# A change to a kernel

A Trainium2 kernel in raw Bass. Each change is traced through the code before it is run; then its result is given, and at the end why.

## The inputs

From the reference program:

~~~python
D_MODEL = 2048
BATCH = 1
SEQ = 256
DEPTH = 1
MLA_HEADS = 8
MLA_Q_RANK = 512
MLA_KV_RANK = 256
MLA_NOPE_DIM = 128
MLA_ROPE_DIM = 64
MLA_V_DIM = 128
MLA_QK_DIM = MLA_NOPE_DIM + MLA_ROPE_DIM
MLA_Q_BLOCK = 128
MOBA_HEADS = 8
MOBA_HEAD_DIM = 128
MOBA_BLOCK = 256
MOBA_TOPK = 3
MOBA_Q_CHUNK = 32
MLA_WIDTH = MLA_HEADS * MLA_V_DIM
MOBA_WIDTH = MOBA_HEADS * MOBA_HEAD_DIM
MIX_WIDTH = MLA_WIDTH + MOBA_WIDTH
IN_SPLITS = (MLA_Q_RANK, MLA_KV_RANK, MLA_ROPE_DIM, MOBA_WIDTH, MOBA_WIDTH, MOBA_WIDTH)
IN_PROJ_DIM = sum(IN_SPLITS)
FFN_DIM = 5632
ROPE_THETA = 10000.0
NORM_EPS = 1e-6
NEG_INF = -1e30
kernel_name = "hymba_mla_moba_macaron_block"
_drawn_inputs = setup_inputs
def setup_inputs(seed: int = 0) -> dict:
    key = jax.random.key(seed)
    ks = jax.random.split(key, 24)
    def w(k, fan_in, fan_out):
        return jax.random.normal(k, (DEPTH, fan_in, fan_out), jnp.float32) * fan_in ** -0.5
    def g(k, n):
        return 1.0 + 0.02 * jax.random.normal(k, (DEPTH, n), jnp.float32)
    return {
        "x": jax.random.normal(ks[0], (BATCH, SEQ, D_MODEL), jnp.float32),
        "ffn1_pre_g": g(ks[1], D_MODEL),
        "ffn1_w_gate": w(ks[2], D_MODEL, FFN_DIM),
        "ffn1_w_up": w(ks[3], D_MODEL, FFN_DIM),
        "ffn1_w_down": w(ks[4], FFN_DIM, D_MODEL),
        "ffn1_post_g": g(ks[5], D_MODEL),
        "mix_pre_g": g(ks[6], D_MODEL),
        "w_in": w(ks[7], D_MODEL, IN_PROJ_DIM),
        "mla_q_norm_g": g(ks[8], MLA_Q_RANK),
        "mla_kv_norm_g": g(ks[9], MLA_KV_RANK),
        "mla_w_uq": w(ks[10], MLA_Q_RANK, MLA_HEADS * MLA_QK_DIM),
        "mla_w_ukv": w(ks[11], MLA_KV_RANK, MLA_HEADS * (MLA_NOPE_DIM + MLA_V_DIM)),
        "mla_out_g": g(ks[12], MLA_WIDTH),
        "moba_out_g": g(ks[13], MOBA_WIDTH),
        "w_out": w(ks[14], MIX_WIDTH, D_MODEL),
        "mix_post_g": g(ks[15], D_MODEL),
        "ffn2_pre_g": g(ks[16], D_MODEL),
        "ffn2_w_gate": w(ks[17], D_MODEL, FFN_DIM),
        "ffn2_w_up": w(ks[18], D_MODEL, FFN_DIM),
        "ffn2_w_down": w(ks[19], FFN_DIM, D_MODEL),
        "ffn2_post_g": g(ks[20], D_MODEL),
    }
def setup_inputs(seed=0):
    import zlib
    import numpy as np
    out = dict(_drawn_inputs(seed))
    spreads = {}
    factors = {'ffn1_pre_g': 3.056,
     'ffn1_post_g': 4.423,
     'mla_q_norm_g': 6.387,
     'mla_kv_norm_g': 4.056,
     'mla_out_g': 22.667,
     'moba_out_g': 21.73,
     'mix_post_g': 10.629,
     'ffn2_pre_g': 19.875,
     'ffn2_post_g': 35.069}
    for name, (base, spread) in spreads.items():
        noise = np.random.default_rng([zlib.crc32(name.encode()), seed]).standard_normal(out[name].shape)
        drawn = base * np.exp(spread * noise) if base else spread * noise
        out[name] = __import__('jax').numpy.asarray(drawn.astype(out[name].dtype))
    for name, factor in factors.items():
        out[name] = (out[name] * factor).astype(out[name].dtype)
    return out
~~~

## The kernel

This version passes the check below. Parts that the changes do not touch are left out, as marked.

~~~python
from collections import namedtuple
from contextlib import ExitStack
import numpy as np
import concourse.bass as bass
from concourse import mybir
P = 128
TILES = 2
TOKENS = P * TILES
D = 2048
DC = D // P
FFN = 5632
FB = 256
N_FB = FFN // FB
FC = FFN // P
HEADS = 8
HD = 128
ROPE = 64
Q_RANK, KV_RANK = 512, 256
QC, KVC = Q_RANK // P, KV_RANK // P
BANK = 512
RAW = 4
PIECE = 2048
# ... lines 23 to 26 left out
UNITS = (N_FB - DENSE) // 2
PAIRS, D_PAIRS = 5, 3
W_CHUNKS, D_CHUNKS = 2 * PAIRS, 2 * D_PAIRS
PLAIN_CHUNKS = (DC - W_CHUNKS) // 2
OPERAND, D_OPERAND, PLAIN_WIDTH = PAIRS * BANK, D_PAIRS * BANK, PLAIN_CHUNKS * BANK
EPS = 1e-6
MASKED = -1e30
MOBA_SCALE = float(HD) ** -0.5
MLA_SCALE = float(HD + ROPE) ** -0.5
IN_BLOCKS, UQ_BLOCKS, UKV_BLOCKS, OUT_BLOCKS = 8, 4, 4, 4
LAT = KV_RANK + ROPE
UQ_WIDTH = 2 * (HD + ROPE)
GU1 = 0
DOWN1 = GU1 + 4 * N_FB
DP = 32
IN = DOWN1 + DP
UQ = IN + 4 * IN_BLOCKS
UKV = UQ + UQ_BLOCKS
OUT = UKV + UKV_BLOCKS
GU2 = OUT + 4 * OUT_BLOCKS
DOWN2 = GU2 + 4 * N_FB
PIECES = DOWN2 + DP
HALF = DP // 2
# ... lines 50 to 65 left out
G_ROWS = 4 * DC + QC + KVC
# ... lines 67 to 78 left out
def piece(first, i=0, step=0):
    return Piece(first + step * i, first % RAW, fills_before(first) + (step // RAW) * i, first % 2)
Unit = namedtuple("Unit", "u even")
FIRST, SECOND, LAST, TAIL = (Unit(n, n % 2 == 0) for n in (1, 2, UNITS, UNITS + 1))
# ... lines 83 to 89 left out
L_A, L_B, L_C, L_D = range(PLAIN)
# ... lines 91 to 105 left out
D_ORDER = (O_P1, O_P3, O_P2, O_P7, O_P5, O_P6, O_P4)
D_GROUPS = 4
D_STEPS = len(D_ORDER) * D_GROUPS
D_HALF = D_STEPS // 2
# ... lines 110 to 112 left out
DOWN_QUAD_AT = {R22: 0, R11: 1, R21: 2, R12: 3}
OP_RAW = {O_P1: R11, O_P3: R22, O_P7: R22, O_P6: R11, O_P5: R12, O_P2: R21, O_P4: R21}
DOWN_RAW = {O_P1: R11, O_P3: R22, O_P7: R22, O_P6: R11, O_P5: R12, O_P2: R21, O_P4: R21}
def build_layer(nc, x, xT_in, stream, paired, gains, post_gains, rope, out):
    ctx = ExitStack()
    with ctx:
        def sb(name, shape, dt=F32, stack=ctx):
            return stack.enter_context(nc.sbuf_tensor(name, shape, dt))
# ... lines 121 to 130 left out
        rows = sb("rows", [P, TILES, D])
        raw = sb("raw", [P, RAW + 1, PIECE])
        with ExitStack() as s:
            w_tail = sb("w_tail", [P, 4, PIECE], F32, s)
        w_hi = sb("w_hi", [P, 2, PIECE], F32R)
        w_lo = sb("w_lo", [P, 2, PIECE], F32R)
        with ExitStack() as s:
            act_hi = sb("act_hi", [P, DC, TOKENS], F32R, s)
            act_lo = sb("act_lo", [P, DC, TOKENS], F32R, s)
# ... lines 140 to 152 left out
        with ExitStack() as s:
            sb("first_hid", [P, 4, TOKENS], F32, s)
            ahead = sb("ahead", [P, RAW, PIECE], F32, s)
            a11_hi = sb("a11_hi", [P, PAIRS, P], F32R, s)
# ... lines 157 to 162 stand in the diff
        v1 = sb("v1", [P, TILES, HEADS * HD])
        heads = sb("heads", [P, TILES, D])
# ... lines 165 to 167 left out
        with ExitStack() as s:
            hid_split = sb("hid_split", [P, 2, 2, 2, TOKENS], F32R, s)
# ... lines 170 to 175 stand in the diff
        lat_hi = sb("lat_hi", [P, QC + KVC, TOKENS], F32R)
        lat_lo = sb("lat_lo", [P, QC + KVC, TOKENS], F32R)
        with ExitStack() as s:
# ... lines 179 to 213 left out
        ident = sb("ident", [P, P])
        mask = sb("mask", [P, 2 * P])
        gain = sb("gain", [P, G_ROWS])
# ... lines 217 to 222 left out
        banks = ctx.enter_context(nc.psum_tensor("banks", [P, 8, BANK], F32))
# ... lines 224 to 235 left out
        lo_ready = sem("lo_ready")
# ... lines 237 to 239 left out
        piece_used = sem("piece_used")
        tile0_done = sem("tile0_done")
        rows_ready = sem("rows_ready")
        quad_turned = sem("quad_turned")
        act_hi_ready = sem("act_hi_ready")
        act_ready = sem("act_ready")
# ... lines 246 to 249 left out
        taken = sem("taken")
# ... lines 251 to 277 left out
        hid_lo_ready = sem("hid_lo_ready")
        down_hi_ready = sem("down_hi_ready")
        down_lo_ready = sem("down_lo_ready")
# ... lines 281 to 284 left out
        side_ready = sem("side_ready")
        end_kept = sem("end_kept")
        end_step = sem("end_step")
        end_added = sem("end_added")
        y_scaled = sem("y_scaled")
# ... lines 290 to 306 left out
        def cut(t, slot, chunks, width):
            return t[:, slot, 0:chunks * width].rearrange("p (c n) -> p c n", c=chunks)
        def result(block, t):
            return banks[:, 2 * (block % 2) + t, :]
        def tile_of(t):
            return slice(t * P, (t + 1) * P)
        def quarter(k):
            return slice(k * BANK, (k + 1) * BANK)
        def down_banks(half, t):
            return ((6, 0), (2, 4))[half][t]
# ... lines 317 to 319 left out
        def act_split(turn, c):
# ... lines 321 to 326 stand in the diff
            return quads[:, QUAD_AT[q], :]
        def down_quad(q):
            at = DOWN_QUAD_AT[q] * D_OPERAND
# ... lines 330 to 386 left out
        def down_piece_of(stage, n):
            return Piece(stage + n, (4, 3)[n % 2], plain_fills(GU1 if stage == DOWN1 else GU2, TAIL, L_C) + n // 2,
                         n % 2)
# ... lines 390 to 429 left out
        def rs_of(job, t=TILES - 1):
# ... lines 431 to 433 left out
        def _(sp):
# ... lines 435 to 525 left out
            def load_down_stage(stage, gain_row_use):
# ... lines 527 to 531 left out
                for n in range(1, D_STEPS):
# ... lines 533 to 546 left out
                    last = group == D_GROUPS - 1
# ... lines 548 to 550 left out
                    elif op == O_P5 and not last:
                        sp.wait_ge(down_lo_ready, down_step(stage, n))
                        load_down_quad(stage, group + 1, R12)
                    elif op == O_P6 and not last:
                        sp.wait_ge(down_sum_ready, down_sum(stage, group, 4))
                        sp.wait_ge(down_lo_ready, down_step(stage, n))
                        load_down_quad(stage, group + 1, R11)
                    elif op == O_P4 and not last:
# ... lines 559 to 566 stand in the diff
                    sp.dma_start(raw[:, pc.slot, :], stream[pc.index, :, :]).then_inc(raw_landed[pc.slot], 16)
            def load_row_late(n, stage):
                sp.wait_ge(piece_used, stage)
                sp.dma_start(gain_row[:, :], post_gains[n, :].partition_broadcast(P)).then_inc(gain_row_landed, 16)
            def load_gain_row(n, uses):
                sp.wait_ge(y_scaled, uses)
                sp.dma_start(gain_row[:, :], post_gains[n, :].partition_broadcast(P)).then_inc(gain_row_landed, 16)
            sp.dma_start(raw[:, 0, 0:PIECE // 2], stream[0, :, 0:PIECE // 2]).then_inc(first_landed, 16)
# ... lines 575 to 672 left out
        @block.scalar
# ... lines 674 to 692 stand in the diff
                    act.wait_ge(squared, squares[0])
                nc.scalar.activation(scratch, of, ACT.Square, accum_out=sumsq[:, tile, col:col + 1])\
                  .then_inc(squared, 1)
                squares[0] += 1
            def gate(stage, b, parity):
                first, job = (B_GU1, R_PRE1) if stage == GU1 else (B_GU2, R_PRE2)
                if not (isinstance(b, int) and b == 0):
                    act.wait_ge(taken, 2 * first + 2 * b)
                for t in range(TILES):
                    nc.scalar.activation(silu[:, t, :], result(parity, t)[:, 0:FB], ACT.Silu,
                                         scale=rs[:, job, t:t + 1]).then_inc(silu_ready, 1)
            def plain_high(stage, v, k):
                if k == L_A and v.u is SECOND.u:
                    free = used(stage, FIRST, B_3)
# ... lines 707 to 822 left out
            def gate_up(stage, turn):
                if turn == 0:
# ... lines 825 to 835 left out
                    for half in range(2):
                        cols = slice(half * PIECE // 2, (half + 1) * PIECE // 2)
                        nc.scalar.activation(w_hi[:, 1, cols], raw[:, 1, cols], ACT.Copy)\
# ... lines 839 to 852 stand in the diff
                        act.wait_ge(rows_landed[t], 16)
                    square(rows[:, t, :], junk[:, :], t, 0)
# ... lines 855 to 857 left out
                act.wait_ge(rs_ready, rs_of(R_PRE1 if stage == GU1 else R_PRE2))
# ... lines 859 to 904 left out
            def side_high(stage, group, k):
# ... lines 906 to 910 left out
                if k == SIDE_SUMS:
                    act.wait_ge(side_summed, 3 * (D_GROUPS * down(stage) + group) + 3)
# ... lines 913 to 916 left out
            def keep_end(stage, half):
# ... lines 918 to 932 stand in the diff
                act.wait_ge(plain_landed[pc.split], 16 * (pc.fills + 1))
                for j in range(2):
                    cols = slice(j * D // 2, (j + 1) * D // 2)
                    nc.scalar.activation(w_hi[:, pc.split, cols], raw[:, pc.slot, cols], ACT.Copy)                      .then_inc(last_hi_ready, 1)
# ... lines 937 to 944 left out
            def down_proj(gu_stage, stage):
# ... lines 946 to 953 left out
                for n in range(1, D_STEPS + 1):
# ... lines 955 to 971 left out
                    elif op == O_P7 and group % 2:
                        keep_end(stage, half)
                    elif op == O_P4 and group < D_GROUPS - 1:
# ... lines 975 to 981 stand in the diff
                for t in range(TILES):
                    ins = nc.scalar.copy(qkT[:, bass.ds(4 * j, 4), tile_of(t)],
# ... lines 984 to 1001 left out
            def keep_k2(j):
                act.wait_ge(turned, T_UKV + j + 1)
                for t in range(TILES):
                    b = banks[:, 4 + t, :].rearrange("p (h n) -> p h n", h=4)
# ... lines 1006 to 1017 stand in the diff
                take_high(piece(IN + 5), 4 * LAT)
                take_high(piece(IN + 6), 4 * LAT)
                take_high(piece(IN + 7), 4 * LAT)
# ... lines 1021 to 1088 left out
            def attention():
                for u in range(2, 2 * HEADS + 2):
# ... lines 1091 to 1100 left out
                    if u in (HEADS + 6, HEADS + 7):
                        turn_high(2, 0, ((0, 1), (2, 3))[u - HEADS - 6])
                    if u == HEADS + 9:
# ... lines 1104 to 1116 stand in the diff
                take_high(piece(OUT + 3))
                turn_high(2, 3)
# ... lines 1119 to 1140 stand in the diff
            square_last()
        @block.vector
# ... lines 1143 to 1157 stand in the diff
            def multiply_hidden(stage, b, bank):
                turns, job, before = (T_GU1, R_PRE1, 0) if stage == GU1 else (T_GU2, R_PRE2, N_FB)
                if not (isinstance(b, int) and b == 0):
                    dve.wait_ge(turned, b + turns)
                for t in range(TILES):
                    dve.wait_ge(silu_ready, b * 2 + (2 * before + t + 1))
# ... lines 1164 to 1243 left out
            def spread_rs(stage):
                job = R_PRE1 if stage == GU1 else R_PRE2
# ... lines 1246 to 1249 left out
                nc.vector.reciprocal(inv[:, 0, :], rs[:, job, :]).then_inc(inv_ready, 1)
# ... lines 1251 to 1257 stand in the diff
                  .then_inc(norm_step, 1)
# ... lines 1259 to 1266 left out
            def sum_pairs(stage):
                def at(op):
# ... lines 1269 to 1278 left out
                nc.vector.tensor_tensor(sum_at(S2), sum_at(S4), at(A11), ALU.subtract).then_inc(norm_step, 1)
                dve.wait_ge(norm_step, 5 * ffn(stage) + 4)
                nc.vector.tensor_tensor(sum_at(S4), at(A12), sum_at(S2), ALU.add).then_inc(norm_step, 1)
# ... lines 1282 to 1285 left out
            def split_a11(stage):
# ... lines 1287 to 1311 stand in the diff
            def take_low_last(pc):
# ... lines 1313 to 1329 left out
                def add(t, k):
                    nc.vector.scalar_tensor_tensor(
                        out=rows[:, t, quarter(k)], in0=scaled[:, t, quarter(k)], scalar=rs[:, R_POST2, t:t + 1],
                        in1=rows[:, t, quarter(k)], op0=ALU.mult, op1=ALU.add).then_inc(rows_ready, 1)
# ... lines 1334 to 1387 left out
            def take_both_down(stage, n):
                take_low_down(down_piece_of(stage, n))
                hid_low_down(stage, down_piece_of(stage, n), n)
# ... lines 1391 to 1452 left out
            def end_third(stage, half):
# ... lines 1454 to 1457 left out
                dve.wait_ge(piece_used, stage + HALF * half + 14)
                end_add(down_banks(half, 1) + 1, 7)
                dve.wait_ge(down_used, down_step(stage, D_HALF * half + 13))
# ... lines 1461 to 1466 stand in the diff
                                        gain_row[:, cols], ALU.mult).then_inc(y_scaled, 1)
            def down_proj(gu_stage, stage, sums_before, gain_loads):
                dve.wait_ge(piece_used, used(gu_stage, LAST, O_P5))
# ... lines 1470 to 1476 left out
                for n in range(1, D_STEPS + 1):
                    half, i = (n - 1) // D_HALF, (n - 1) % D_HALF
# ... lines 1479 to 1487 stand in the diff
                    if n < D_STEPS:
# ... lines 1489 to 1491 left out
                    if i < D_HALF - 1:
                        hid_low_down(stage, pc, ahead)
# ... lines 1494 to 1499 stand in the diff
                        pass
                    elif op == O_P1:
# ... lines 1502 to 1731 left out
            def mix_out():
# ... lines 1733 to 1741 left out
                for n in range(1, OUT_BLOCKS):
                    take_low(piece(OUT + 4 * n))
                    take_low(piece(OUT + 4 * n + 1))
                    for t in range(TILES):
# ... lines 1746 to 1752 stand in the diff
                                        ALU.mult).then_inc(y_scaled, 1)
            for j in range(4):
# ... lines 1755 to 1758 left out
                nc.vector.tensor_tensor(w_lo[:, 0, quarter(j)], raw[:, 0, quarter(j)], w_hi[:, 0, quarter(j)],
                                        ALU.subtract).then_inc(chunk_lo_ready if j < 3 else lo_ready, 1)
                turn_low(0, 0, (j,))
            for half in range(2):
# ... lines 1763 to 1767 left out
                nc.vector.tensor_tensor(w_lo[:, 1, cols], raw[:, 1, cols], w_hi[:, 1, cols],
                                        ALU.subtract).then_inc(lo_ready if half else chunk_lo_ready, 1)
                turn_low(0, 1, (2 * half, 2 * half + 1))
            take_low(piece(GU1 + 2))
            turn_low(0, 2)
            take_low(piece(GU1 + 3))
# ... lines 1774 to 1780 stand in the diff
            attention()
# ... lines 1782 to 1787 left out
        def _(pe):
            def three_passes(out_ap, hi, lo, rhs_hi, rhs_lo, start, stop, chain=False):
                nc.tensor.matmul(out_ap, hi, rhs_hi, start=start, stop=False, skip_group_check=chain)
                nc.tensor.matmul(out_ap, hi, rhs_lo, start=False, stop=False, skip_group_check=chain)
# ... lines 1792 to 1803 stand in the diff
                        c = 4 * k + j
# ... lines 1805 to 1811 stand in the diff
                    pe.wait_ge(mix_lo_half, 1)
                elif early is None:
# ... lines 1814 to 1822 stand in the diff
                        pe.wait_ge(chunk_lo_ready, j + 1)
                    elif early == 0:
                        pe.wait_ge(lo_ready, 1)
                    elif early == 1 and j == 0:
                        pe.wait_ge(chunk_lo_ready, 4)
# ... lines 1828 to 1850 stand in the diff
                pe.wait_ge(lo_ready, made(stage, v, k))
                bank = FAR_BANK if k in (L_B, L_C) else near_bank(owner)
                chunk = W_CHUNKS if k in (L_D, L_B) else W_CHUNKS + PLAIN_CHUNKS
# ... lines 1854 to 1988 left out
            def down_product(gu_stage, stage, n):
# ... lines 1990 to 1998 left out
                for a in range(D_PAIRS):
                    hi, lo = side_act(op, a)
# ... lines 2001 to 2003 left out
            def down_proj(gu_stage, stage):
                blocks = B_GU1 if gu_stage == GU1 else B_GU2
                for half in range(2):
                    down_piece(stage, HALF * half, None if half else 2 * (blocks + N_FB))
# ... lines 2008 to 2021 stand in the diff
                    hi = hid_split[:, pc.split, 0, j, tile_of(t)]
                    lo = hid_split[:, pc.split, 1, j, tile_of(t)]
                    for lhs, rhs in ((hi, rhs_hi), (hi, rhs_lo), (lo, rhs_hi)):
                        mm = nc.tensor.matmul(banks[:, down_banks(1, t) + n, :], lhs, rhs[:, j, quarter(n)],
                                              start=False, stop=True, skip_group_check=True)
                    return mm
                pe.wait_ge(hid_lo_ready, 2 * DP - 1)
# ... lines 2029 to 2060 left out
            def mix_in():
                first_block(IN, B_IN, 1)
# ... lines 2063 to 2069 stand in the diff
                    if i == 1:
                        turn_latent(QC, KVC, 6, Q_RANK, 2 * B_IN + 4)
                        pe.wait_ge(pe_rows, 2)
                        for v in range(2):
                            for t in range(TILES):
                                at = v * TOKENS + t * P
# ... lines 2076 to 2168 left out
            def attention():
                for u in range(3, 2 * HEADS + 3):
# ... lines 2171 to 2177 left out
                    if u == HEADS + 5:
# ... lines 2179 to 2208 stand in the diff
                turn(2, 3)
                for i in range(2, 4):
                    out_piece(piece(OUT + i), i, 0, 2)
                for n in range(1, OUT_BLOCKS):
                    for i in range(4):
# ... lines 2214 to 2220 stand in the diff
            pe.wait_ge(consts_made, 1)
            gate_up(GU1, 0)
# ... lines 2223 to 2240 left out
        groups, cols, chunks, _, width = a.shape
# ... lines 2242 to 2244 left out
        rows, cols = m.shape
# ... lines 2246 to 2248 left out
        both = np.concatenate([gate, up], axis=4)
# ... lines 2250 to 2254 left out
        for half in range(2):
# ... lines 2256 to 2304 left out
~~~

## The check

Each version is built for the chip and then run in the instruction-level simulator with its race detector on. The run must end, and the outputs must be finite and agree with the reference within bounds. A version can fail by a data race, a semaphore race, a deadlock, NaN or inf, wrong values, a read of memory that it has not written, or a refusal by the build. The simulator fills memory that was never written with NaN and refuses most reads of bytes that still belong to an earlier tile.

## Change 1, to the kernel above

~~~diff
--- before.py
+++ after.py
@@ -157,6 +157,8 @@
             a11_lo = sb("a11_lo", [P, PAIRS, P], F32R, s)
             kept7 = sb("kept7", [P, BANK], F32, s)
         with ExitStack() as s:
+            spare = sb("spare", [P, 2, 2, PIECE], F32R, s)
+        with ExitStack() as s:
             mix_hi = sb("mix_hi", [P, DC // 2, TOKENS], F32R, s)
             mix_lo = sb("mix_lo", [P, DC // 2, TOKENS], F32R, s)
         qkT = sb("qkT", [P, 2 * HEADS, TOKENS])
@@ -170,6 +172,10 @@
         with ExitStack() as s:
             op_hi1 = sb("op_hi1", [P, OPERAND], F32R, s)
             silu = sb("silu", [P, TILES, FB], F32, s)
+        with ExitStack() as s:
+            spare_hi = sb("spare_hi", [P, PIECE], F32R, s)
+            sb("spare_gap", [P, PIECE // 2], F32, s)
+            spare_lo = sb("spare_lo", [P, PIECE], F32R, s)
         with ExitStack() as s:
             sb("junk_at", [P, 2, 2, 2, TOKENS], F32, s)
             junk = sb("junk", [P, D], BF16, s)
@@ -321,6 +327,36 @@
             if turn == 2 and c < DC // 2:
                 return mix_hi[:, c, :], mix_lo[:, c, :]
             return act_hi[:, c, :], act_lo[:, c, :]
+        def split_of(pc):
+            at = pc.index if isinstance(pc.index, int) else None
+            if at in (IN, IN + 1):
+                return spare[:, at - IN, 0, :], spare[:, at - IN, 1, :]
+            if at == GU2 - 1:
+                return spare[:, 1, 0, :], spare[:, 1, 1, :]
+            if at == GU2 + 1:
+                return spare_hi[:, :], spare_lo[:, :]
+            slot = 1 if at == GU2 else pc.split
+            return w_hi[:, slot, :], w_lo[:, slot, :]
+        def cut_row(t, chunks, width):
+            return t[:, 0:chunks * width].rearrange("p (c n) -> p c n", c=chunks)
+        def split_free(pc):
+            free = {IN + 2: IN - 1, IN + 3: IN, GU2 - 1: OUT + 3, GU2: GU2 - 2, GU2 + 1: OUT + 3, GU2 + 2: GU2 - 1,
+                    GU2 + 3: GU2 + 1}
+            return free.get(pc.index, pc.index - 1) if isinstance(pc.index, int) else pc.index - 1
+        def act_count(turn, k, j, t=None):
+            first = {0: 0, 1: DC, 2: DC + 24, 3: 2 * DC + 24}[turn]
+            if turn in (0, 2):
+                return first + 4 * k + j + 1
+            if k < 2:
+                return first + 8 * (1 if t is None else t) + 4 * k + j + 1
+            return first + 16 + 4 * (k - 2) + j + 1
+        def quads_turned(turn, k, t=None):
+            first = {1: 0, 2: 6, 3: 10}[turn]
+            if turn == 2:
+                return first + k + 1
+            return first + (2 * t + k + 1 if k < 2 else 4 + k - 1)
+        def turned_tile(k, j):
+            return banks[:, 6 + k, tile_of(j)]
         def turned_chunk(turn, c):
             return xT[:, c, :] if turn == 0 else turn_at(turn, c // 4, c % 4)
         def quad_raw(q):
@@ -559,8 +595,10 @@
                         sp.wait_ge(down_lo_ready, down_step(stage, n))
                         load_down_quad(stage, group + 1, R21)
             def load_mix_first():
-                sp.wait_ge(down_lo_ready, D_STEPS)
+                sp.wait_ge(down_lo_ready, D_STEPS - 1)
                 for n in range(RAW):
+                    if n == 1:
+                        sp.wait_ge(down_lo_ready, D_STEPS)
                     if n == RAW - 1:
                         sp.wait_ge(lo_ready, IN)
                     pc = piece(IN + n)
@@ -674,19 +712,39 @@
         def _(act):
             def take_high(pc, width=PIECE):
                 act.wait_ge(raw_landed[pc.slot], 16 * (pc.fills + 1))
-                if not (isinstance(pc.index, int) and pc.index < 2):
-                    act.wait_ge(piece_used, pc.index - 1)
-                nc.scalar.activation(w_hi[:, pc.split, 0:width], raw[:, pc.slot, 0:width], ACT.Copy)\
+                if isinstance(pc.index, int) and pc.index in (IN, IN + 1):
+                    act.wait_ge(hid_lo_ready, DP - 2)
+                    act.wait_ge(side_ready, 3 * D_GROUPS)
+                elif not (isinstance(pc.index, int) and pc.index < 2):
+                    act.wait_ge(piece_used, split_free(pc))
+                nc.scalar.activation(split_of(pc)[0][:, 0:width], raw[:, pc.slot, 0:width], ACT.Copy)\
                   .then_inc(hi_ready, 1)
             def turn_high(turn, k, chunks=range(4)):
                 if turn == 0:
                     act.wait_ge(xT_landed[k], 16)
                 else:
-                    act.wait_ge(quad_turned, 4 * (turn - 1) + k + 1)
+                    act.wait_ge(quad_turned, quads_turned(turn, k))
                 for j in chunks:
                     c = 4 * k + j
                     nc.scalar.activation(act_split(turn, c)[0], turned_chunk(turn, c), ACT.Copy,
                                          scale=gain[:, DC * turn + c:DC * turn + c + 1]).then_inc(act_hi_ready, 1)
+            def turn_high_tile(turn, t, k):
+                act.wait_ge(quad_turned, quads_turned(turn, k, t))
+                for j in range(4):
+                    c = 4 * k + j
+                    nc.scalar.activation(act_hi[:, c, tile_of(t)], turned_tile(k, j), ACT.Copy,
+                                         scale=gain[:, DC * turn + c:DC * turn + c + 1]).then_inc(act_hi_ready, 1)
+            def border_high(first, turn, square_tile):
+                square_tile(0)
+                turn_high_tile(turn, 0, 0)
+                turn_high_tile(turn, 0, 1)
+                square_tile(1)
+                turn_high_tile(turn, 1, 0)
+                take_high(piece(first + 2))
+                turn_high_tile(turn, 1, 1)
+                turn_high(turn, 2)
+                take_high(piece(first + 3))
+                turn_high(turn, 3)
             squares = [0]
             def square(of, scratch, tile, col):
                 if squares[0]:
@@ -839,14 +897,11 @@
                           .then_inc(hi_ready if half else chunk_hi_ready, 1)
                         if half == 0:
                             turn_high(turn, 1, (0, 1))
-                else:
-                    turn_high(turn, 0)
-                turn_high(turn, 1, range(4) if turn else (2, 3))
-                take_high(piece(stage + 2))
-                turn_high(turn, 2)
-                take_high(piece(stage + 3))
-                turn_high(turn, 3)
-                if turn == 0:
+                    turn_high(turn, 1, (2, 3))
+                    take_high(piece(stage + 2))
+                    turn_high(turn, 2)
+                    take_high(piece(stage + 3))
+                    turn_high(turn, 3)
                     take_high(piece(stage + 4))
                 for t in range(TILES):
                     if turn == 0:
@@ -918,15 +973,14 @@
                 act.wait_ge(end_added, 4 * (2 * down(stage) + half))
                 act.wait_ge(down_used, down_step(stage, D_HALF * half + len(D_ORDER)))
                 nc.scalar.copy(end_part(1), banks[:, down_bank(D_HALF * half), :]).then_inc(end_kept, 1)
-            def square_down(stage, half):
+            def square_down(stage, half, t):
                 done = (half + 1) * HALF
-                for t in range(TILES):
-                    if t == 0:
-                        act.wait_ge(tile0_done, done + (DP + OUT_BLOCKS if stage == DOWN2 else 0))
-                    else:
-                        act.wait_ge(piece_used, stage + done)
-                    b = down_banks(half, t)
-                    square(banks[:, b:b + 2, :].rearrange("p b n -> p (b n)"), junk[:, 0:D // 2], t, half)
+                if t == 0:
+                    act.wait_ge(tile0_done, done + (DP + OUT_BLOCKS if stage == DOWN2 else 0))
+                else:
+                    act.wait_ge(piece_used, stage + done)
+                b = down_banks(half, t)
+                square(banks[:, b:b + 2, :].rearrange("p b n -> p (b n)"), junk[:, 0:D // 2], t, half)
             def take_high_last(pc):
                 act.wait_ge(piece_used, pc.index - 1)
                 nc.scalar.copy(hid_split[:, pc.split, 0], hidT[:, FC - 2:FC, :]).then_inc(last_hid_ready, 1)
@@ -975,7 +1029,8 @@
                         side_high(stage, group + 1, SIDE_A11)
                     if n == D_HALF:
                         take_pair_down(stage, HALF)
-                        square_down(stage, 0)
+                        for t in range(TILES):
+                            square_down(stage, 0, t)
                         take_pair_down(stage, HALF + 1)
             def keep_qk(j):
                 act.wait_ge(turned, T_QK + 1 + j)
@@ -1006,12 +1061,6 @@
                     ins = nc.scalar.copy(k2T[:, 2 * j:2 * j + 2, tile_of(t)], b[:, 0:2, :])
                 ins.then_inc(kept, 1)
             def mix_in():
-                turn_high(1, 0)
-                turn_high(1, 1)
-                take_high(piece(IN + 2))
-                turn_high(1, 2)
-                take_high(piece(IN + 3))
-                turn_high(1, 3)
                 for t in range(TILES):
                     square(rows[:, t, :], junk[:, :], t, 0)
                 take_high(piece(IN + 4), 4 * LAT)
@@ -1104,13 +1153,12 @@
                         turn_high(2, 1)
                 for t in range(TILES):
                     square_heads(1, t)
-            def square_out(n):
-                for t in range(TILES):
-                    if t == 0:
-                        act.wait_ge(tile0_done, DP + n + 1)
-                    else:
-                        act.wait_ge(piece_used, OUT + 4 * n + 4)
-                    square(result(n, t), junk[:, 0:BANK], t, n)
+            def square_out(n, t):
+                if t == 0:
+                    act.wait_ge(tile0_done, DP + n + 1)
+                else:
+                    act.wait_ge(piece_used, OUT + 4 * n + 4)
+                square(result(n, t), junk[:, 0:BANK], t, n)
             def mix_out():
                 take_high(piece(OUT + 2))
                 turn_high(2, 2)
@@ -1119,22 +1167,23 @@
                 for n in range(1, OUT_BLOCKS):
                     take_high(piece(OUT + 4 * n))
                     take_high(piece(OUT + 4 * n + 1))
-                    square_out(n - 1)
+                    for t in range(TILES):
+                        square_out(n - 1, t)
                     take_high(piece(OUT + 4 * n + 2))
                     take_high(piece(OUT + 4 * n + 3))
-                take_high(piece(GU2))
-                square_out(OUT_BLOCKS - 1)
-                take_high(piece(GU2 + 1))
             act.dma_start(gain[:, :], gains).then_inc(gains_landed, 16)
             gate_up(GU1, 0)
             down_proj(GU1, DOWN1)
             take_high(piece(IN))
-            square_down(DOWN1, 1)
             take_high(piece(IN + 1))
+            border_high(IN, 1, lambda t: square_down(DOWN1, 1, t))
             mix_in()
             latent_up()
             attention()
             mix_out()
+            take_high(piece(GU2))
+            take_high(piece(GU2 + 1))
+            border_high(GU2, 3, lambda t: square_out(OUT_BLOCKS - 1, t))
             gate_up(GU2, 3)
             down_proj(GU2, DOWN2)
             take_high_last(down_piece_of(DOWN2, DP - 1))
@@ -1143,15 +1192,24 @@
         def _(dve):
             def take_low(pc, width=PIECE):
                 dve.wait_ge(hi_ready, pc.index + 1)
-                nc.vector.tensor_tensor(w_lo[:, pc.split, 0:width], raw[:, pc.slot, 0:width],
-                                        w_hi[:, pc.split, 0:width], ALU.subtract).then_inc(lo_ready, 1)
+                hi, lo = split_of(pc)
+                nc.vector.tensor_tensor(lo[:, 0:width], raw[:, pc.slot, 0:width], hi[:, 0:width], ALU.subtract)\
+                  .then_inc(lo_ready, 1)
+            def turn_low_tile(turn, t, k):
+                for j in range(4):
+                    c = 4 * k + j
+                    dve.wait_ge(act_hi_ready, act_count(turn, k, j, t))
+                    nc.vector.scalar_tensor_tensor(
+                        out=act_lo[:, c, tile_of(t)], in0=turned_tile(k, j),
+                        scalar=gain[:, DC * turn + c:DC * turn + c + 1], in1=act_hi[:, c, tile_of(t)], op0=ALU.mult,
+                        op1=ALU.subtract).then_inc(act_ready, 1)
             def turn_low(turn, k, chunks=range(4)):
                 for j in chunks:
                     c = 4 * k + j
                     if turn == 0 and k == 0:
                         dve.wait_ge(act_hi_ready, j + 1)
                     elif j % 2 == 0:
-                        dve.wait_ge(act_hi_ready, DC * turn + c + 2)
+                        dve.wait_ge(act_hi_ready, act_count(turn, k, j) + 1)
                     nc.vector.scalar_tensor_tensor(
                         out=act_split(turn, c)[1], in0=turned_chunk(turn, c),
                         scalar=gain[:, DC * turn + c:DC * turn + c + 1], in1=act_split(turn, c)[0], op0=ALU.mult, op1=ALU.subtract).then_inc(act_ready, 1)
@@ -1251,7 +1309,7 @@
                 dve.wait_ge(inv_ready, 2 * ffn(stage) + 1)
                 nc.vector.tensor_scalar(inv[:, 1, :], inv[:, 0, :], -1.0, None, ALU.mult).then_inc(inv_ready, 1)
             def join_split(stage):
-                dve.wait_ge(act_ready, (0 if stage == GU1 else 3 * DC) + W_CHUNKS)
+                dve.wait_ge(act_ready, act_count(0 if stage == GU1 else 3, (W_CHUNKS - 1) // 4, (W_CHUNKS - 1) % 4))
                 nc.vector.tensor_tensor(normed[:, :, :, :].rearrange("p a o n -> p (a o n)"),
                                         act_hi[:, 0:W_CHUNKS, :].rearrange("p c n -> p (c n)"),
                                         act_lo[:, 0:W_CHUNKS, :].rearrange("p c n -> p (c n)"), ALU.add)\
@@ -1287,25 +1345,36 @@
                 dve.wait_ge(pair_hi_ready, 2 * ffn(stage) + 2)
                 nc.vector.tensor_tensor(a11_lo[:, :, :], normed[:, :, A11, :], a11_hi[:, :, :], ALU.subtract)\
                   .then_inc(pair_ready, 1)
-            def add_residual(job, turn, scale_last, following=None):
+            def add_residual(job, turn, scale_tile, following):
                 def add(k, t):
                     if k == 0:
-                        scale_last(t)
                         dve.wait_ge(rows_landed[t], 16 * 2)
                         dve.wait_ge(rs_ready, rs_of(job, t))
-                        dve.wait_ge(y_scaled, scaled_parts[job] - 1 + t)
+                    dve.wait_ge(y_scaled, scaled_parts[job] - 2 if k < 2 else scaled_parts[job] - 1 + t)
                     nc.vector.scalar_tensor_tensor(
                         out=rows[:, t, quarter(k)], in0=scaled[:, t, quarter(k)], scalar=rs[:, job, t:t + 1],
                         in1=rows[:, t, quarter(k)], op0=ALU.mult, op1=ALU.add).then_inc(rows_ready, 1)
-                for k in range(4):
-                    for t in range(TILES):
-                        add(k, t)
-                    if k >= 1:
-                        if k == 3:
-                            take_low(piece(following + 2))
-                        turn_low(turn, k - 1)
-                    if k == 1:
-                        take_low(piece(following + 1))
+                take_low(piece(following))
+                if turn == 3:
+                    take_low(piece(following + 1))
+                add(0, 0)
+                add(1, 0)
+                scale_tile(0)
+                turn_low_tile(turn, 0, 0)
+                if turn == 1:
+                    take_low(piece(following + 1))
+                turn_low_tile(turn, 0, 1)
+                add(0, 1)
+                add(1, 1)
+                turn_low_tile(turn, 1, 0)
+                scale_tile(1)
+                add(2, 0)
+                turn_low_tile(turn, 1, 1)
+                add(2, 1)
+                take_low(piece(following + 2))
+                turn_low(turn, 2)
+                add(3, 0)
+                add(3, 1)
                 take_low(piece(following + 3))
                 turn_low(turn, 3)
             scaled_parts = {R_POST1: 4, R_POST_MIX: 4 + 2 * OUT_BLOCKS}
@@ -1461,6 +1530,8 @@
                 end_add(down_banks(half, 1), 3)
             def scale_down(half, sums_before, t):
                 cols = slice(half * D // 2, (half + 1) * D // 2)
+                if half:
+                    dve.wait_ge(end_added, 8)
                 dve.wait_ge(squared, sums_before + t + 1)
                 b = down_banks(half, t)
                 nc.vector.tensor_tensor(scaled[:, t, cols], banks[:, b:b + 2, :].rearrange("p b n -> p (b n)"),
@@ -1479,9 +1550,10 @@
                     ahead = HALF * half + i + 2
                     pc = down_piece_of(stage, ahead)
                     last = stage == DOWN2 and ahead == DP - 1
-                    if not last:
+                    early = stage == DOWN1 and ahead == DP - 1
+                    if not last and not early:
                         take_low_down(pc)
-                    if i == D_HALF - 1 and not last:
+                    if i == D_HALF - 1 and not last and not early:
                         hid_low_down(stage, pc, ahead)
                     if i == D_HALF - 1 and half == 0:
                         side_low(stage, D_GROUPS // 2, SIDE_A11)
@@ -1494,6 +1566,8 @@
                     if i == D_HALF - 2:
                         if stage == DOWN2 and half:
                             take_low_last(down_piece_of(DOWN2, DP - 1))
+                        if stage == DOWN1 and half:
+                            take_both_down(stage, DP - 1)
                         end_third(stage, half)
                     group, op = down_group(n), D_ORDER[n % len(D_ORDER)]
                     if n == D_STEPS:
@@ -1746,7 +1820,6 @@
                         scale_out(n - 1, t)
                     take_low(piece(OUT + 4 * n + 2))
                     take_low(piece(OUT + 4 * n + 3))
-                take_low(piece(GU2))
             def scale_out(n, t):
                 dve.wait_ge(squared, 16 + 2 * n + t + 1)
                 nc.vector.tensor_tensor(scaled[:, t, quarter(n)], result(n, t), gain_row[:, quarter(n)],
@@ -1774,7 +1847,6 @@
             turn_low(0, 3)
             gate_up(GU1)
             down_proj(GU1, DOWN1, 2, 1)
-            take_low(piece(IN))
             add_residual(R_POST1, 1, lambda t: scale_down(1, 4, t), IN)
             mix_in()
             latent_up()
@@ -1792,12 +1864,12 @@
                 return nc.tensor.matmul(out_ap, lo, rhs_hi, start=False, stop=stop, skip_group_check=chain)
             def turn(n_turn, k):
                 source = heads if n_turn == 2 else rows
-                if n_turn != 2 and k >= 2:
-                    pe.wait_ge(act_ready, DC * n_turn + 4 * (k - 1))
+                if n_turn != 2 and k == 2:
+                    pe.wait_ge(act_ready, act_count(n_turn, 1, 3, 1))
                 if n_turn == 2 and k == 1:
                     pe.wait_ge(peaked, 2 * HEADS)
                 if n_turn == 2 and k == 3:
-                    pe.wait_ge(act_ready, DC * n_turn + 8)
+                    pe.wait_ge(act_ready, act_count(2, 1, 3))
                 for t in range(TILES):
                     pe.wait_ge(rows_ready, 8 * (n_turn - 1) + 2 * k + t + 1)
                     for j in range(4):
@@ -1805,7 +1877,15 @@
                         mm = nc.tensor.transpose(turn_at(n_turn, k, j)[:, tile_of(t)],
                                                  source[:, t, c * P:(c + 1) * P], ident[:, :])
                 mm.then_inc(quad_turned, 1)
-            def dense_piece(pc, i, blk, parity, width=BANK, n_turn=None):
+            def turn_tile(n_turn, t, k):
+                if t:
+                    pe.wait_ge(act_ready, act_count(n_turn, k, 3, 0))
+                pe.wait_ge(rows_ready, 8 * (n_turn - 1) + 2 * t + k + 1)
+                for j in range(4):
+                    c = 4 * k + j
+                    mm = nc.tensor.transpose(turned_tile(k, j), rows[:, t, c * P:(c + 1) * P], ident[:, :])
+                mm.then_inc(quad_turned, 1)
+            def dense_piece(pc, i, blk, parity, width=BANK, n_turn=None, middle=None):
                 early = pc.index if isinstance(pc.index, int) and pc.index < 2 else None
                 halves = isinstance(pc.index, int) and pc.index == IN + 8
                 if halves:
@@ -1814,9 +1894,11 @@
                     pe.wait_ge(lo_ready, pc.index + 1)
                 if i == 0 and not (isinstance(blk, int) and blk in (B_GU1, B_GU1 + 1)):
                     pe.wait_ge(taken, blk * 2 - 2)
-                rhs_hi, rhs_lo = cut(w_hi, pc.split, 4, width), cut(w_lo, pc.split, 4, width)
+                rhs_hi, rhs_lo = (cut_row(w, 4, width) for w in split_of(pc))
                 for j in range(4):
                     c = 4 * i + j
+                    if j == 2 and middle is not None:
+                        turn(*middle)
                     if halves and j == 2:
                         pe.wait_ge(lo_ready, pc.index + 1)
                     if early == 0 and j < 3:
@@ -1828,23 +1910,39 @@
                     elif early == 1 and j == 2:
                         pe.wait_ge(lo_ready, 2)
                     if n_turn is not None:
-                        pe.wait_ge(act_ready, DC * n_turn + c + 1)
+                        pe.wait_ge(act_ready, act_count(n_turn, i, j))
                     for t in range(TILES):
                         mm = three_passes(result(parity, t)[:, 0:width], act_hi[:, c, tile_of(t)],
                                           act_lo[:, c, tile_of(t)], rhs_hi[:, j, :], rhs_lo[:, j, :],
                                           start=(c == 0), stop=(c == DC - 1))
                 mm.then_inc(piece_used, 1)
+            def tile_product(pc, i, parity, t, n_turn, js):
+                rhs_hi, rhs_lo = (cut_row(w, 4, BANK) for w in split_of(pc))
+                for j in js:
+                    c = 4 * i + j
+                    pe.wait_ge(act_ready, act_count(n_turn, i, j, t))
+                    mm = three_passes(result(parity, t), act_hi[:, c, tile_of(t)], act_lo[:, c, tile_of(t)],
+                                      rhs_hi[:, j, :], rhs_lo[:, j, :], start=(c == 0), stop=False)
+                return mm
             def first_block(at, blk, n_turn):
                 if n_turn:
-                    turn(n_turn, 0)
-                    turn(n_turn, 1)
-                dense_piece(piece(at), 0, blk, 0, BANK, n_turn)
-                if n_turn:
+                    pe.wait_ge(lo_ready, at + 1)
+                    pe.wait_ge(taken, blk * 2 - 2)
+                    tile_product(piece(at), 0, 0, 0, n_turn, range(4))
+                    pe.wait_ge(lo_ready, at + 2)
+                    tile_product(piece(at + 1), 1, 0, 0, n_turn, range(3))
+                    turn_tile(n_turn, 1, 0)
+                    tile_product(piece(at + 1), 1, 0, 0, n_turn, (3,))
+                    tile_product(piece(at), 0, 0, 1, n_turn, (0, 1))
+                    turn_tile(n_turn, 1, 1)
+                    tile_product(piece(at), 0, 0, 1, n_turn, (2, 3)).then_inc(piece_used, 1)
+                    tile_product(piece(at + 1), 1, 0, 1, n_turn, range(3))
                     turn(n_turn, 2)
-                dense_piece(piece(at + 1), 1, blk, 0, BANK, n_turn)
-                if n_turn:
-                    turn(n_turn, 3)
-                dense_piece(piece(at + 2), 2, blk, 0, BANK, n_turn)
+                    tile_product(piece(at + 1), 1, 0, 1, n_turn, (3,)).then_inc(piece_used, 1)
+                    dense_piece(piece(at + 2), 2, blk, 0, BANK, n_turn, (n_turn, 3))
+                else:
+                    for i in range(3):
+                        dense_piece(piece(at + i), i, blk, 0, BANK, n_turn)
                 dense_piece(piece(at + 3), 3, blk, 0, BANK, n_turn)
             def plain_product(stage, v, k, owner):
                 turn = plain_turn(k)
@@ -2008,14 +2106,41 @@
                     for i in range(D_HALF):
                         down_product(gu_stage, stage, D_HALF * half + i)
                         n = HALF * half + i + 1
-                        if not (stage == DOWN2 and n == DP - 2):
+                        if n != DP - 2:
                             down_piece(stage, n)
                         if half == 0 and i == 0:
                             turn_hidden(gu_stage, N_FB - 1)
-                    if not (stage == DOWN2 and half):
+                    if not half:
                         down_piece(stage, HALF * half + HALF - 1)
+                if stage == DOWN1:
+                    border_pieces()
                 if stage == DOWN2:
                     last_pieces(down_piece_of(stage, DP - 2), down_piece_of(stage, DP - 1))
+            def border_pieces():
+                def passes(n, t, js):
+                    pc = down_piece_of(DOWN1, n)
+                    rhs_hi, rhs_lo = cut(w_hi, pc.split, 2, D // 2), cut(w_lo, pc.split, 2, D // 2)
+                    for j in js:
+                        hi = hid_split[:, pc.split, 0, j, tile_of(t)]
+                        lo = hid_split[:, pc.split, 1, j, tile_of(t)]
+                        for lhs, rhs in ((hi, rhs_hi), (hi, rhs_lo), (lo, rhs_hi)):
+                            for k in range(2):
+                                mm = nc.tensor.matmul(banks[:, down_banks(1, t) + k, :], lhs, rhs[:, j, quarter(k)],
+                                                      start=False, stop=True, skip_group_check=True)
+                    return mm
+                pe.wait_ge(hid_lo_ready, DP - 1)
+                pe.wait_ge(lo_ready, DOWN1 + DP - 1)
+                pe.wait_ge(end_added, 6)
+                passes(DP - 2, 0, range(2)).then_inc(tile0_done, 1)
+                pe.wait_ge(hid_lo_ready, DP)
+                pe.wait_ge(lo_ready, DOWN1 + DP)
+                passes(DP - 1, 0, range(2)).then_inc(tile0_done, 1)
+                pe.wait_ge(end_added, 8)
+                passes(DP - 2, 1, range(2)).then_inc(piece_used, 1)
+                passes(DP - 1, 1, (0,))
+                turn_tile(1, 0, 0)
+                turn_tile(1, 0, 1)
+                passes(DP - 1, 1, (1,)).then_inc(piece_used, 1)
             def last_pieces(before, last):
                 def passes(pc, t, n, j):
                     rhs_hi, rhs_lo = cut(w_hi, pc.split, 2, D // 2), cut(w_lo, pc.split, 2, D // 2)
@@ -2063,7 +2188,7 @@
                 for i in range(4):
                     dense_piece(piece(IN + 4 + i), i, B_IN + 1, 1, LAT)
                     if i == 1:
-                        pe.wait_ge(act_ready, 2 * DC)
+                        pe.wait_ge(act_ready, act_count(1, 3, 3))
                         turn_latent(0, QC, 4, 0, 2 * B_IN + 2).then_inc(turned, 1)
                 for i in range(4):
                     dense_piece(piece(IN + 8 + i), i, B_IN + 2, 0)
@@ -2179,30 +2304,49 @@
                         turn(2, 0)
                     if u == HEADS + 8:
                         turn(2, 1)
+            def out_chunk(pc, i, n, j, t):
+                rhs_hi, rhs_lo = (cut_row(w, 4, BANK) for w in split_of(pc))
+                c = 4 * i + j
+                hi, lo = act_split(2, c)
+                return three_passes(result(n, t), hi[:, tile_of(t)], lo[:, tile_of(t)],
+                                    rhs_hi[:, j, :], rhs_lo[:, j, :], start=(c == 0), stop=(c == DC - 1))
             def out_piece(pc, i, n, n_turn=None):
                 pe.wait_ge(lo_ready, pc.index + 1)
-                rhs_hi, rhs_lo = cut(w_hi, pc.split, 4, BANK), cut(w_lo, pc.split, 4, BANK)
-                def chunk(j, t):
-                    c = 4 * i + j
-                    hi, lo = act_split(2, c)
-                    return three_passes(result(n, t), hi[:, tile_of(t)], lo[:, tile_of(t)],
-                                        rhs_hi[:, j, :], rhs_lo[:, j, :], start=(c == 0), stop=(c == DC - 1))
                 if i < 3:
                     for j in range(4):
                         if n_turn is not None:
-                            pe.wait_ge(act_ready, DC * n_turn + 4 * i + j + 1)
+                            pe.wait_ge(act_ready, act_count(2, i, j))
                         for t in range(TILES):
-                            mm = chunk(j, t)
+                            mm = out_chunk(pc, i, n, j, t)
                     mm.then_inc(piece_used, 1)
                 else:
                     if n_turn is not None:
-                        pe.wait_ge(act_ready, DC * (n_turn + 1))
+                        pe.wait_ge(act_ready, act_count(2, 3, 3))
                     for t in range(TILES):
                         for j in range(4):
-                            mm = chunk(j, t)
+                            mm = out_chunk(pc, i, n, j, t)
                         mm.then_inc(piece_used if t else tile0_done, 1)
+            def out_border():
+                n = OUT_BLOCKS - 1
+                before, last = piece(GU2 - 2), piece(GU2 - 1)
+                pe.wait_ge(lo_ready, before.index + 1)
+                for j in range(4):
+                    out_chunk(before, 2, n, j, 0)
+                pe.wait_ge(lo_ready, last.index + 1)
+                for j in range(4):
+                    mm = out_chunk(last, 3, n, j, 0)
+                mm.then_inc(tile0_done, 1)
+                for j in range(4):
+                    mm = out_chunk(before, 2, n, j, 1)
+                mm.then_inc(piece_used, 1)
+                for j in range(4):
+                    if j == 2:
+                        turn_tile(3, 0, 0)
+                        turn_tile(3, 0, 1)
+                    mm = out_chunk(last, 3, n, j, 1)
+                mm.then_inc(piece_used, 1)
             def mix_out():
-                pe.wait_ge(act_ready, 2 * DC + 4)
+                pe.wait_ge(act_ready, act_count(2, 0, 3))
                 out_piece(piece(OUT), 0, 0)
                 turn(2, 2)
                 out_piece(piece(OUT + 1), 1, 0, 2)
@@ -2214,7 +2358,9 @@
                         if i == 0 and n >= 2:
                             pe.wait_ge(squared, 16 + 2 * (n - 1))
                             pe.wait_ge(y_scaled, 4 + 2 * (n - 1))
-                        out_piece(piece(OUT + 4 * n + i), i, n)
+                        if n < OUT_BLOCKS - 1 or i < 2:
+                            out_piece(piece(OUT + 4 * n + i), i, n)
+                out_border()
             pe.wait_ge(mask_cleared, 1)
             for _ in range(WARM):
                 nc.tensor.matmul(banks[:, 5, 0:P], mask[:, 0:P], mask[:, 0:P], start=True, stop=True)
~~~

### Trace

1. The hunks in order.
   - New buffers `spare` (32 KiB, overlaid), `spare_hi`, `spare_gap` and `spare_lo`.
   - Helpers `split_of`, `split_free`, `act_count`, `quads_turned` and `turned_tile` (banks 6 and 7).
   - SP: `load_mix_first` starts at `D_STEPS - 1`.
   - ACT: `take_high` through `split_of`, `turn_high_tile`, `border_high`; squares per tile; first pieces of `IN` and `GU2` moved.
   - DVE: `take_low` through `split_of`, `turn_low_tile`, new counts, reordered `add_residual`, an `end_added` wait in `scale_down`, piece DP-1 taken earlier.
   - PE: `turn`, `turn_tile`, `dense_piece` with `middle`, `tile_product`, `first_block`, `border_pieces`, `out_chunk`, `out_border`.

2. Space. `spare` is 2*2*2048*4 = 32768 bytes. It overlays `qkT` (16 KiB), `v1` (8 KiB) and 8 KiB of `heads`. `spare_hi`, gap and `spare_lo` take 8+4+8 = 20 KiB; the gap covers bytes 8 to 12 KiB, exactly where `junk` sits behind `junk_at`. Scoped tensors are overlays, so little or no growth appears.

3. Do `mix_hi` and `mix_lo` collide with `spare[:, 1]` at piece GU2-1? They fill bytes 0 to 16 KiB of the overlay, and `spare[:, 1]` starts at 16 KiB. It covers `v1` and tile 0 of `heads`. `heads` is last read by `turn(2, 3)`, issued before `out_piece` of OUT+2, and `split_free` waits `piece_used >= OUT+3`. Transposes and matmuls complete in order on TensorE, so this write is safe. The SP loads of `ahead` for GU2 are left out, as are the writers of `op_hi1`; nothing is claimed about them.

4. Slots of `w_hi`. IN=120, OUT=160, GU2=176. IN+2 writes slot 0 at `piece_used >= IN-1`, so IN-2 is finished. IN+3 writes slot 1 at IN. GU2 writes slot 1 at GU2-2, when GU2-3 is finished. GU2+2 writes slot 0 at GU2-1, when GU2-2 is finished. GU2+3 writes slot 1 at GU2+1, when GU2 is finished. Each last reader is covered.

5. `quad_turned`. Turn 1 on PE issues (t0,k0)=1, (t0,k1)=2, (t1,k0)=3, (t1,k1)=4, k2=5, k3=6. `quads_turned(1, 0, 1)` = 0+2+0+1 = 3, and k=2 gives 5. Turn 2 starts at 6, turn 3 at 10. The numbers agree.

6. `act_count`. Turn 1 starts at 16: t0 ends at 24, t1 at 32, k2 at 36, k3 at 40. Turn 2 starts at 40, turn 3 at 56. `turn(1, 2)` waits 32, so both tile quads have left banks 6 and 7. `join_split` at stage GU2 gets chunk 9: 56+16+2 = 74, right.

7. Down pieces of DOWN1. In half 1 PE runs piece 16 and then 17 to 29, so `piece_used` is DOWN1+30 at `border_pieces`. `end_third` waits stage+16+14, the same number. The four steps of the border then give `tile0_done` two and `piece_used` two, ending at IN. `square_down` t=0 needs 32 of `tile0_done`; t=1 needs IN. The total agrees.

8. Is there a cycle at the border? PE needs `rows_ready` 1 and 2 before the last half of piece DP-1. DVE supplies them by `add(0, 0)` and `add(1, 0)`, which need tile 0's rows and statistic and `y_scaled >= 2`. ACT squares tile 1 only after turning tile 0 high, and PE finishes IN after the two `turn_tile` calls. DVE's `add(0, 1)` comes after `turn_low_tile(1, 0, 1)`. Adds count (2,0)=5, (2,1)=6, (3,0)=7, (3,1)=8, matching `turn` k=2 and k=3. No cycle in the printed lines.

9. Banks at the border. Half 0 of the down result uses 6,7 and 0,1; both were scaled before `rows_ready` 1, through `y_scaled >= 2`. Half 1 uses 2,3 and 4,5. `tile_product` writes banks 0 and 1 after the `turn_tile` calls, so they are free. In `out_border` block 3 uses banks 2,3, and block 2 was scaled under `y_scaled >= 10`. These close.

10. `turn_tile` reuse: for t=1 it waits `act_ready >= act_count(n, k, 3, 0)`. That is after DVE's fourth low of tile 0, which followed ACT's high, so the PE write into bank 6+k has no reader beside it.

11. The two readers of a turned tile. `turned_tile(k, j)` is `banks[:, 6 + k, tile_of(j)]`: all four j, 128 columns each, lie in one bank. ACT's `turn_high_tile` reads j=0,1,2,3 back to back, incrementing `act_hi_ready` after each. DVE's `turn_low_tile` does `dve.wait_ge(act_hi_ready, act_count(turn, k, j, t))` for each j. With turn 1, t=0, k=0: DVE starts j=0 at value 17. ACT has only finished j=0 then and next issues j=1 on bank 6. DVE reads bank 6 columns 0 to 127 while ACT reads bank 6 columns 128 to 255.

12. Is anything ordering ACT's j=1 against DVE's j=0? ACT waits only for `quad_turned` before the loop, so nothing holds it for DVE. DVE waits for 17, not 20. Both read all 128 partitions. The Trainium skill's PSUM page states that two engines on one bank and quadrant at once collide, reads against reads included, even at disjoint columns.

13. Does the earlier layout avoid this? In `turn_low` the wait sits at even j and asks for `act_count(turn, k, j) + 1`. There a chunk has 256 columns, two to a bank, so DVE enters a bank only when ACT has finished both chunks in it. `scale_down` and `scale_out` likewise wait for `squared`, although the product needs no sum of squares; that keeps ACT and DVE out of one bank together. The new per-chunk wait loses this protection with four chunks to a bank.

14. The same happens at each of t=0,1 and k=0,1, for turns 1 and 3. A middle trip: turn 1, t=1, k=0, j=1 waits 26 while ACT may read j=2 in bank 6. Only j=3 is clear within its own bank. `turn_high(turn, 2)` and `turn_low(turn, 2)` keep the paired wait and are clean.

15. Weighing. Slots, counters and the border's order close in the printed lines. The unordered ACT and DVE reads of bank 6 are met first, at the border after DOWN1, and ACT proceeds straight on, so overlap is expected on essentially every schedule. The remaining doubt is whether the detector counts two reads in a bank as a conflict; the waits of the passing code suggest it does. The forecast is a PSUM bank conflict.

Verdict before the run: it fails with a data race (chance of passing: 27 in 100).

### Result

The version failed with a data race.

~~~text
PsumBankConflict: PSUM bank conflict (core 0): DVE READ(banks) and the earlier Activation READ(banks) both use PSUM bank 6, partitions 0-31, and nothing orders them: the earlier instruction is Activation instruction #348 and engine DVE is only synchronized with Activation instructions through #345.
Prior Instruction I-2022 : ACT Activation out=[dt.float32r@act_hi_set+768:[[4096, 128], [1, 128]]] in=[dt.float32@banks_set+3456:[[4096, 128], [1, 128]], 0, dt.float32@gain_set+19:[[70, 128], [1, 1]], 0] func=ActivationFunctionType.Copy  update:S[act_hi_ready]++1
Current Instruction I-4127 : DVE TensorScalarPtr wait:S[act_hi_ready]>=17 out=[dt.float32r@act_lo_set:[[4096, 128], [1, 128]]] in=[dt.float32@banks_set+3072:[[4096, 128], [1, 128]], dt.float32@gain_set+16:[[70, 128], [1, 1]], dt.float32r@act_hi_set:[[4096, 128], [1, 128]]] op0=AluOpType.mult reverse0=False op1=AluOpType.subtract reverse1=False apply_transpose=False is_tensor_scalar_addr=False is_scalar_tensor_tensor=True is_tensor_tensor_scan=False negate_second_output=False  update:S[act_ready]++1
~~~

## Trying a fix

Steps 11 and 12 found this. DVE `I-4127` reads bank 6 at 3072 (j=0) after `act_hi_ready` 17; ACT `I-2022` reads 3456, which is j=3. DVE must wait for the tile quad's fourth ACT increment before its first read; `turn_low` already does this per bank.

~~~diff
--- before.py
+++ after.py
@@ -1197,7 +1197,7 @@
                   .then_inc(lo_ready, 1)
             def turn_low_tile(turn, t, k):
+                dve.wait_ge(act_hi_ready, act_count(turn, k, 3, t))
                 for j in range(4):
                     c = 4 * k + j
-                    dve.wait_ge(act_hi_ready, act_count(turn, k, j, t))
                     nc.vector.scalar_tensor_tensor(
                         out=act_lo[:, c, tile_of(t)], in0=turned_tile(k, j),
~~~

The wait becomes 20 for turn 1's first quad, so all four ACT reads of bank 6 finish before DVE reads it; bank 7, tile 1 and turn 3 follow the same rule. No count changes, and ACT needs nothing from DVE inside a quad, so no cycle appears. What remains is a later fault that this one hid, most likely around `spare` and the left-out SP loads at GU2. Chance of passing: 86 in 100.

The patched version failed with a data race.

~~~text
RaceCondition: Single-core race (core 0)
WRITE(spare_lo) without proper synchronization with prior op WRITE(scaled) which is DVE instruction #761, but this WRITE is only synchronized with DVE instructions through #760.
Prior Instruction I-4734 : DVE TensorTensor wait:S[squared]>=21 out=[dt.float32@scaled_set+1024:[[4096, 128], [1, 512]]] in=[dt.float32@banks_set:[[4096, 128], [1, 512]], dt.float32@gain_row_set+1024:[[2048, 128], [1, 512]]] op=AluOpType.mult  update:S[y_scaled]++1
Current Instruction I-4744 : DVE TensorTensor wait:S[hi_ready]>=178 out=[dt.float32r@spare_lo_set:[[2048, 128], [1, 2048]]] in=[dt.float32@raw_set+2048:[[10240, 128], [1, 2048]], dt.float32r@spare_hi_set:[[2048, 128], [1, 2048]]] op=AluOpType.subtract  update:S[lo_ready]++1
~~~

### A second try, on top of the first

The first fault is gone: the run passes the IN border, and a second fault that it hid now shows. `I-4744` is `take_low(piece(GU2 + 1))`, `hi_ready` 178, and writes `spare_lo`. `I-4734`, `squared` 21, is `scale_out(2, 0)` and writes `scaled` in bytes the two share. `spare_lo` starts 12 KiB into its overlay, exactly where `lat_hi` and `lat_lo` end, so `scaled` likely follows them. A wait alone is no cure: `add` reads `scaled` after this write. The piece needs another home. Slot 0 of `w_hi` and `w_lo` is free once GU2-2 is used, at `piece_used` GU2-1. GU2+2 then takes slot 0 after GU2+1, at GU2+2, so ACT must turn tile 1's second quad before waiting. GU2 stays in slot 1 and GU2+3 follows it there.

~~~diff
--- before.py
+++ after.py
@@ -174,8 +174,4 @@
             silu = sb("silu", [P, TILES, FB], F32, s)
         with ExitStack() as s:
-            spare_hi = sb("spare_hi", [P, PIECE], F32R, s)
-            sb("spare_gap", [P, PIECE // 2], F32, s)
-            spare_lo = sb("spare_lo", [P, PIECE], F32R, s)
-        with ExitStack() as s:
             sb("junk_at", [P, 2, 2, 2, TOKENS], F32, s)
             junk = sb("junk", [P, D], BF16, s)
@@ -334,12 +330,10 @@
             if at == GU2 - 1:
                 return spare[:, 1, 0, :], spare[:, 1, 1, :]
-            if at == GU2 + 1:
-                return spare_hi[:, :], spare_lo[:, :]
-            slot = 1 if at == GU2 else pc.split
+            slot = 1 if at == GU2 else 0 if at == GU2 + 1 else pc.split
             return w_hi[:, slot, :], w_lo[:, slot, :]
         def cut_row(t, chunks, width):
             return t[:, 0:chunks * width].rearrange("p (c n) -> p c n", c=chunks)
         def split_free(pc):
-            free = {IN + 2: IN - 1, IN + 3: IN, GU2 - 1: OUT + 3, GU2: GU2 - 2, GU2 + 1: OUT + 3, GU2 + 2: GU2 - 1,
+            free = {IN + 2: IN - 1, IN + 3: IN, GU2 - 1: OUT + 3, GU2: GU2 - 2, GU2 + 1: GU2 - 1, GU2 + 2: GU2 + 2,
                     GU2 + 3: GU2 + 1}
             return free.get(pc.index, pc.index - 1) if isinstance(pc.index, int) else pc.index - 1
@@ -741,6 +735,6 @@
                 square_tile(1)
                 turn_high_tile(turn, 1, 0)
+                turn_high_tile(turn, 1, 1)
                 take_high(piece(first + 2))
-                turn_high_tile(turn, 1, 1)
                 turn_high(turn, 2)
                 take_high(piece(first + 3))
~~~

No split piece shares bytes with `scaled` any more, and each slot's last reader is counted before its next write. The new risk is a deadlock at `piece_used` GU2+2. PE reaches it with both tile quads, the `add(2, t)` rows and pieces GU2 and GU2+1, none of which needs GU2+2, and DVE takes that piece only after `add(2, 1)`. A left-out load into bytes of `spare[:, 1]` remains the main doubt. Chance of passing: 77 in 100.

The patched version passed the check.

The pass confirms both cures: DVE enters a turned bank after ACT's last read, and GU2+1 no longer overwrites `scaled`. It was not run on a chip. Given up are the earlier waits of these splits in `split_free`, OUT+3 for GU2+1 and GU2-1 for GU2+2. The move in `border_high` also delays IN+2, which needed no new place. That `scaled` follows `lat_lo`, and that `turn_low` guards each bank, were guesses at left-out lines.

## Why change 1 failed

Two rules decide the two faults. The first is the PSUM page's, in the Trainium skill: two engines must not use one bank and quadrant at once, even to read disjoint columns. Before the change no turn was split by tile. The quads that PE turned into PSUM went through `turn_low`, whose wait at each even j also counted the chunk after it.

The second is one of lifetime. Scoped buffers are overlays, so bytes of one may be written only when whatever else lives in those bytes is dead. `scaled` is live through the whole border: `scale_tile(1)` still fills tile 1, and `add(3, 0)` and `add(3, 1)` read its last quarters. Before the change GU2+1 was split into `w_hi` and `w_lo`, away from `scaled`. The overlap is in the simulator's message; where `scaled` begins is in left-out lines. More waiting in the same place would have ordered the writes and still lost data.

By that page a chip would be harmed wherever the reads overlap: error 1004, and mostly wrong data. Not run.

The trace in hindsight. The forecast was right, and steps 11 and 12 decided it. Recounted, 26 in step 14, 74 in step 6, piece indices 120, 160 and 176, and DOWN1+30 in step 7 all hold. The result settles the doubt of step 15, since the checker does count two reads. Step 13's "two to a bank" rests on the left-out `turn_at`, and step 15's overlap on "essentially every schedule" is a guess. The trace missed a second fault: step 2 placed the gap over the bytes of `junk` but did not follow `spare_lo` from 12 to 20 KiB of its overlay, where it met `scaled`. Step 4 checked the slots of `w_hi` but not this piece's own buffers. In the patched version GU2+1 uses slot 0 and the order of the border still closes.

To carry over. When two engines touch the same PSUM bank and 32-partition quadrant, check that every access of one is ordered against every access of the other, reads included, and not just those to the chunk in hand. Where the first engine reads several chunks of a bank without waiting for the second, as here, the second engine's first wait has to cover the last of those reads. When it adds an overlay, follow every byte of it and ask what living there is still to be read.
